# A change to a kernel

A Trainium2 kernel in Tile. Each change is traced through the code before it is run; then its result is given, and at the end why.

## The inputs

From the reference program:

~~~python
D_MODEL = 1024
BATCH = 1
SEQ = 1024
DEPTH = 2
N_MIXERS = 2
N_ATTN_LAYERS = (DEPTH + 1) // 2
N_SGU_LAYERS = DEPTH // 2
N_HEADS = 16
N_KV_HEADS = 4
HEAD_DIM = 64
Q_PER_KV = N_HEADS // N_KV_HEADS
WINDOW = 128
BLOCK = 128
Q_DIM = N_HEADS * HEAD_DIM
KV_DIM = N_KV_HEADS * HEAD_DIM
QKV_DIM = Q_DIM + 2 * KV_DIM
ALIBI_MAX_BIAS = 8.0
CHUNK = 128
SGU_HALF = 3 * D_MODEL
N_SGU_GROUPS = 8
SGU_GROUP_DIM = SGU_HALF // N_SGU_GROUPS
D_FF = 2816
CONV_WIDTH = 3
EPS = 1e-6
kernel_name = "hybrid_swa_sgu_convffn_trunk"
_drawn_inputs = setup_inputs
def setup_inputs(seed: int = 0) -> dict:
    key = jax.random.key(seed)
    ks = jax.random.split(key, 24)
    f32 = jnp.float32
    def nrm(k, shape, scale):
        return jax.random.normal(k, shape, f32) * scale
    nA, nB = N_ATTN_LAYERS, N_SGU_LAYERS
    return {
        "x": nrm(ks[0], (BATCH, SEQ, D_MODEL), 1.0),
        "attn_w_qkv": nrm(ks[1], (nA, D_MODEL, QKV_DIM), D_MODEL ** -0.5),
        "attn_b_qkv": nrm(ks[2], (nA, QKV_DIM), 0.02),
        "attn_sinks": nrm(ks[3], (nA, N_HEADS), 1.0),
        "attn_w_o": nrm(ks[4], (nA, Q_DIM, D_MODEL), Q_DIM ** -0.5),
        "attn_b_o": nrm(ks[5], (nA, D_MODEL), 0.02),
        "sgu_w_in": nrm(ks[6], (nB, D_MODEL, 2 * SGU_HALF), D_MODEL ** -0.5),
        "sgu_ln_g": 1.0 + nrm(ks[7], (nB, SGU_HALF), 0.05),
        "sgu_ln_b": nrm(ks[8], (nB, SGU_HALF), 0.02),
        "sgu_w_s": nrm(ks[9], (nB, N_SGU_GROUPS, CHUNK, CHUNK), CHUNK ** -0.5),
        "sgu_b_s": 1.0 + nrm(ks[10], (nB, N_SGU_GROUPS, CHUNK), 0.05),
        "sgu_w_out": nrm(ks[11], (nB, SGU_HALF, D_MODEL), SGU_HALF ** -0.5),
        "ffn_w_in": nrm(ks[12], (DEPTH, D_MODEL, 2 * D_FF), D_MODEL ** -0.5),
        "ffn_conv_w": nrm(ks[13], (DEPTH, CONV_WIDTH, D_FF), CONV_WIDTH ** -0.5),
        "ffn_conv_b": nrm(ks[14], (DEPTH, D_FF), 0.02),
        "ffn_w_out": nrm(ks[15], (DEPTH, D_FF, D_MODEL), D_FF ** -0.5),
        "norm_mix_pre": 1.0 + nrm(ks[16], (DEPTH, D_MODEL), 0.05),
        "norm_mix_post": 1.0 + nrm(ks[17], (DEPTH, D_MODEL), 0.05),
        "norm_ffn_pre": 1.0 + nrm(ks[18], (DEPTH, D_MODEL), 0.05),
        "norm_ffn_post": 1.0 + nrm(ks[19], (DEPTH, D_MODEL), 0.05),
    }
def setup_inputs(seed=0):
    import zlib
    import numpy as np
    out = dict(_drawn_inputs(seed))
    spreads = {}
    factors = {'sgu_ln_g': 3.713, 'sgu_ln_b': 21.816, 'ffn_conv_b': 3.548, 'sgu_b_s': 4.823}
    for name, (base, spread) in spreads.items():
        noise = np.random.default_rng([zlib.crc32(name.encode()), seed]).standard_normal(out[name].shape)
        drawn = base * np.exp(spread * noise) if base else spread * noise
        out[name] = __import__('jax').numpy.asarray(drawn.astype(out[name].dtype))
    for name, factor in factors.items():
        out[name] = (out[name] * factor).astype(out[name].dtype)
    return out
~~~

## The kernel

This version passes the check below. Parts that the changes do not touch are left out, as marked.

~~~python
from collections import deque
from contextlib import ExitStack
import concourse.bass as bass
import concourse.tile as tile
from concourse import mybir
from concourse.masks import make_identity
from concourse._compat import with_exitstack
F32 = mybir.dt.float32
F32R = mybir.dt.float32r
AF = mybir.ActivationFunctionType
ALU = mybir.AluOpType
P = 128
D = 1024
S = 1024
KC = D // P
NT = S // P
HALF = 512
NHEAD = 16
QD = 1024
KVD = 256
HD = 64
SGH = 3072
NG = 8
DFF = 2816
EPS = 1e-6
NEG = -1.0e30
GRP = 2
PLAIN_FFN = 1
PLAIN_V = 2
V = lambda nc: nc.vector
G = lambda nc: nc.gpsimd
EN = dict(t1=V, t2=V, t3=G, t4=G)
LOP = 3
@with_exitstack
def trunk_kernel(
    ctx: ExitStack,
    tc: tile.TileContext,
    x, w_qkv, b_qkv, sinks, w_o, b_o,
    sw_in, ln_g, ln_b, w_s, b_s, sw_out,
    fw_in, conv_w, conv_b, fw_out,
    n_mix_pre, n_mix_post, n_ffn_pre, n_ffn_post,
    out,
):
    nc = tc.nc
    x = x[0]
    out = out[0]
    const = ctx.enter_context(tc.tile_pool(name="const", bufs=1))
    hp = ctx.enter_context(tc.tile_pool(name="hp", bufs=1))
    accp = ctx.enter_context(tc.tile_pool(name="accp", bufs=NT))
    rawp = ctx.enter_context(tc.tile_pool(name="rawp", bufs=2))
    wp = ctx.enter_context(tc.tile_pool(name="wp", bufs=8))
    tap = ctx.enter_context(tc.tile_pool(name="tap", bufs=8))
    work = ctx.enter_context(tc.tile_pool(name="work", bufs=3))
    xnp = ctx.enter_context(tc.tile_pool(name="xnp", bufs=4))
    gainp = ctx.enter_context(tc.tile_pool(name="gainp", bufs=1))
    tiny = ctx.enter_context(tc.tile_pool(name="tiny", bufs=4))
    dram = ctx.enter_context(tc.tile_pool(name="dram", bufs=1, space=bass.MemoryType.DRAM))
    psum = ctx.enter_context(tc.tile_pool(name="psum", bufs=4, space=bass.MemoryType.PSUM))
    pso = ctx.enter_context(tc.tile_pool(name="pso", bufs=2, space=bass.MemoryType.PSUM))
    pst = ctx.enter_context(tc.tile_pool(name="pst", bufs=2, space=bass.MemoryType.PSUM))
    def mm_bank():
        return psum.tile([P, HALF], F32, name="mm", tag="mm")
    def out_bank():
        return pso.tile([P, HALF], F32, name="ob", tag="ob")
    def tr_bank():
        return pst.tile([P, HALF], F32, name="tb", tag="tb")
    ident = const.tile([P, P], F32, name="ident")
    make_identity(nc, ident)
    mhalf = const.tile([P, NT], F32, name="mhalf")
    nc.gpsimd.memset(mhalf, -0.5)
    def columns(name, rows):
        stage = work.tile([P, D], F32, name="stage", tag="work")
        n = 0
        for r in rows:
            dst = stage[n:n + r.shape[0], :P]
            if len(r.shape) == 3:
                dst = dst.rearrange("r (i d) -> r i d", i=r.shape[1])
            nc.sync.dma_start(out=dst, in_=r)
            n += r.shape[0]
        t = mm_bank()
        nc.tensor.transpose(out=t[:, :n], in_=stage[:n, :P], identity=ident[:n, :n])
        sb = const.tile([P, n], F32, name=name)
        nc.scalar.copy(out=sb, in_=t[:, :n])
        return sb
    cws, lncols = [], []
    def bcast(name, row, n, pool):
        t = pool.tile([P, n], F32, name=name, tag=name)
        nc.sync.dma_start(out=t, in_=row.partition_broadcast(P))
        return t
    lo_turn = [0]
    def unit(src_aps, shape):
        raw = rawp.tile(shape, F32, name="raw", tag="raw")
        for sl, src in src_aps:
            nc.sync.dma_start(out=raw[sl], in_=src)
        hi = wp.tile(shape, F32R, name="whi", tag="w")
        lo = wp.tile(shape, F32R, name="wlo", tag="w")
        nc.scalar.copy(out=hi, in_=raw)
        lo_turn[0] += 1
        eng = nc.gpsimd if lo_turn[0] % LOP == 0 else nc.vector
        eng.tensor_tensor(out=lo, in0=raw, in1=hi.bitcast(F32), op=ALU.subtract)
        return hi, lo
    ALLS = (slice(None),)
    def in_unit(w, col):
        return unit([(ALLS, w[:, col:col + P].rearrange("(c p) n -> p c n", p=P))], [P, KC, P])
    def out_unit(src_aps):
        return unit(src_aps, [P, D])
    def passes(hi, lo, mhi, mlo):
        return ((hi, mhi), (hi, mlo), (lo, mhi))
    def in_proj(wu, h, half, parts=1):
        ps = mm_bank()
        m = HALF // parts
        for i in range(parts):
            cs = slice(i * m, (i + 1) * m)
            n = 0
            for k in range(KC):
                for a, b in passes(*wu, *h[half]):
                    nc.tensor.matmul(ps[:, cs], a[:, k, :], b[:, k, cs], start=n == 0, stop=n == 3 * KC - 1)
                    n += 1
        return ps
    def half_of(i):
        return slice(i * HALF, (i + 1) * HALF)
    def tok(t):
        return slice(t * P, (t + 1) * P)
    def split_act(pool, src, half_cols):
        hi = pool.tile([P, half_cols], F32R, name="ahi", tag="act")
        lo = pool.tile([P, half_cols], F32R, name="alo", tag="act")
        nc.scalar.copy(out=hi, in_=src)
        nc.vector.tensor_tensor(out=lo, in0=src, in1=hi.bitcast(F32), op=ALU.subtract)
        return hi, lo
    def rstd_of(ss, scale, n=1):
        r = tiny.tile([P, n], F32, name="rstd", tag="rstd")
        nc.gpsimd.tensor_scalar(out=r, in0=ss, scalar1=scale, scalar2=EPS, op0=ALU.mult, op1=ALU.add)
        nc.gpsimd.tensor_tensor(out=r, in0=r, in1=mhalf[:, :n], op=ALU.pow)
        return r
    def rms(src, junk):
        ss = tiny.tile([P, 1], F32, name="ss", tag="ss")
        if len(junk.shape) == 3:
            src = src.rearrange("p (k q) -> p k q", q=P)
        nc.scalar.activation(junk, src, AF.Square, accum_out=ss)
        return rstd_of(ss, 1.0 / D)
    def new_half(i):
        return (hp.tile([P, KC, HALF], F32R, name=f"hhi{i}", tag=f"hhi{i}"),
                hp.tile([P, KC, HALF], F32R, name=f"hlo{i}", tag=f"hlo{i}"))
    deferred = deque()
    def poke(keep=0):
        if len(deferred) > keep:
            deferred.popleft()()
    def flush(keep=0):
        while len(deferred) > keep:
            poke(keep)
    def new_xn():
        flush(3)
        return xnp.tile([P, D], F32, name="xn", tag="xn")
    def h_slots(h, t):
        if len(h) == t // 4:
            h.append(new_half(t // 4))
        return [a[:, :, tok(t % 4)] for a in h[t // 4]]
    def pre_norm(xt, xn, g, h, t):
        hhi, hlo = h_slots(h, t)
        r = rms(xt, hlo)
        nc.vector.scalar_tensor_tensor(out=xn, in0=xt, scalar=r, in1=g, op0=ALU.mult, op1=ALU.mult)
        def transposes():
            for q in range(2):
                tp = tr_bank().rearrange("p (k q) -> p k q", q=P)
                ks = slice(4 * q, 4 * q + 4)
                for k in range(4):
                    nc.tensor.transpose(out=tp[:, k, :], in_=xn[:, tok(4 * q + k)], identity=ident)
                nc.scalar.copy(out=hhi[:, ks], in_=tp)
                nc.vector.tensor_tensor(out=hlo[:, ks], in0=tp, in1=hhi.bitcast(F32)[:, ks], op=ALU.subtract)
        deferred.append(transposes)
    class Sub:
        def __init__(self, x_src, x_dst, g_post, g_pre, bias=None):
            self.x_src, self.x_dst = x_src, x_dst
            self.acc = [None] * NT
            self.bias = bias
            self.gpost = bcast("gpost", g_post, D, gainp)
            self.gpre = None if g_pre is None else bcast("gpre", g_pre, D, gainp)
            self.h = []
            self.banks = 0
        def bank(self):
            self.banks += 1
            return out_bank() if self.bias is not None or self.banks % 3 == 0 else mm_bank()
        def xtile(self, t):
            if self.gpre is not None:
                xt = work.tile([P, D], F32, name="xt", tag="work")
            else:
                if t % 4 == 0:
                    self.xh = [hp.tile([P, 2, D], F32, name="xh", tag=tag) for tag in
                               (("hhi0", "hlo0") if t == 0 else ("hhi1", "hlo1"))]
                xt = self.xh[t // 2 % 2][:, t % 2, :]
            nc.sync.dma_start(out=xt, in_=self.x_src[tok(t), :])
            return xt
        def add(self, chunks, t, last):
            first = self.acc[t] is None
            final = self.gpre is None
            if last:
                xt, y = self.xtile(t), new_xn()
                junk = new_xn() if final else h_slots(self.h, t)[0]
                ss = tiny.tile([P, 2], F32, name="ss2", tag="ss2")
            if first:
                self.acc[t] = accp.tile([P, D], F32, name="acc", tag="acc")
                if self.bias is not None:
                    nc.sync.dma_start(out=self.acc[t], in_=self.bias.partition_broadcast(P))
            for nh in range(2):
                acc = self.acc[t][:, half_of(nh)]
                ps = self.bank()
                n, end = 0, 3 * len(chunks) - 1
                for ahi, alo, whi, wlo in chunks:
                    for a, b in passes(ahi, alo, whi, wlo):
                        nc.tensor.matmul(ps, a, b[:, half_of(nh)], start=n == 0, stop=n == end)
                        n += 1
                if first and self.bias is None:
                    nc.scalar.copy(out=acc, in_=ps)
                else:
                    nc.vector.tensor_tensor(out=acc, in0=ps, in1=acc, op=ALU.add)
                if last:
                    if final:
                        nc.scalar.activation(junk[:, half_of(nh)], acc, AF.Square, accum_out=ss[:, nh:nh + 1])
                    else:
                        nc.scalar.activation(junk[:, 4 * nh:4 * nh + 4, :], acc.rearrange("p (k q) -> p k q", q=P),
                                             AF.Square, accum_out=ss[:, nh:nh + 1])
                    nc.gpsimd.tensor_tensor(out=y[:, half_of(nh)], in0=acc, in1=self.gpost[:, half_of(nh)], op=ALU.mult)
            if last:
                ms = tiny.tile([P, 2], F32, name="ms", tag="ms")
                nc.vector.tensor_scalar(out=ms[:, 0:1], in0=ss[:, 0:1], scalar1=1.0 / D, scalar2=EPS,
                                        op0=ALU.mult, op1=ALU.add)
                nc.vector.scalar_tensor_tensor(out=ms[:, 1:2], in0=ss[:, 1:2], scalar=1.0 / D, in1=ms[:, 0:1],
                                               op0=ALU.mult, op1=ALU.add)
                r = tiny.tile([P, 1], F32, name="rstd", tag="rstd")
                nc.gpsimd.tensor_tensor(out=r, in0=ms[:, 1:2], in1=mhalf[:, :1], op=ALU.pow)
                for cs in ([half_of(0), half_of(1)] if final else [slice(0, D)]):
                    nc.vector.scalar_tensor_tensor(out=xt[:, cs], in0=y[:, cs], scalar=r, in1=xt[:, cs],
                                                   op0=ALU.mult, op1=ALU.add)
                    nc.sync.dma_start(out=self.x_dst[tok(t), cs], in_=xt[:, cs])
                if not final:
                    pre_norm(xt, y, self.gpre, self.h, t)
    def attention(x_src, x_dst, g_in, g_post, g_pre):
        with tc.tile_pool(name="attn", bufs=1) as ap, tc.tile_pool(name="attn2", bufs=2) as ap2, \
                tc.tile_pool(name="aact", bufs=4) as aact:
            h = []
            xts = []
            def load_x(t):
                xt = accp.tile([P, D], F32, name="x0", tag="acc")
                nc.sync.dma_start(out=xt, in_=x_src[tok(t), :])
                xts.append(xt)
            load_x(0)
            gin = bcast("gpre", g_in, D, gainp)
            load_x(1)
            pre_norm(xts[0], new_xn(), gin, h, 0)
            wv = [unit([(ALLS, w_qkv[0, half_of(kk), QD + KVD:].rearrange("(c p) n -> p c n", p=P))],
                       [P, 4, KVD]) for kk in range(2)]
            pre_norm(xts[1], new_xn(), gin, h, 1)
            vb = work.tile([P, D], F32, name="vb", tag="work")[:, :KVD]
            nc.sync.dma_start(out=vb, in_=b_qkv[0, QD + KVD:].partition_broadcast(P))
            qrow = b_qkv[0, 0:QD].rearrange("(p i r d) -> p r i d", p=2, i=2, r=4)
            cols = columns("att_cols", [b_qkv[0, QD:QD + KVD].rearrange("(c d) -> c d", d=P)] +
                           [qrow[p] for p in range(2)])
            kb = ap.tile([P, 2], F32, name="kb")
            nc.vector.tensor_scalar(out=kb, in0=cols[:, 0:2], scalar1=HD ** -0.5, scalar2=None, op0=ALU.mult)
            sk = bcast("sk", sinks[0], NHEAD, ap)
            dist = ap.tile([P, 2 * P], F32, name="dist")
            nc.gpsimd.iota(dist, pattern=[[-1, 2 * P]], base=P, channel_multiplier=1,
                           allow_small_or_imprecise_dtypes=True)
            nc.gpsimd.affine_select(out=dist, in_=dist, compare_op=ALU.is_ge, fill=-NEG, base=P,
                                    pattern=[[-1, 2 * P]], channel_multiplier=1)
            nc.gpsimd.affine_select(out=dist, in_=dist, compare_op=ALU.is_ge, fill=-NEG, base=-1,
                                    pattern=[[1, 2 * P]], channel_multiplier=-1)
            vt2 = [tap.tile([P, 4, KVD], F32, name="vt", tag="ta") for _ in range(2)]
            vt = [vt2[t // 4][:, t % 4, :] for t in range(NT)]
            def v_proj(t):
                ps = mm_bank()
                hhi, hlo = h[t // 4]
                sl = tok(t % 4)
                n = 0
                for k in range(KC):
                    for a, b in passes(hhi, hlo, *wv[k // 4]):
                        nc.tensor.matmul(ps[:, :KVD], a[:, k, sl], b[:, k % 4, :], start=n == 0, stop=n == 23)
                        n += 1
                nc.vector.tensor_tensor(out=vt[t], in0=ps[:, :KVD], in1=vb, op=ALU.add)
            keys = [[tap.tile([P, S], F32R, name="keys", tag="ta") for _ in range(2)] for _ in range(2)]
            ku, qu = {}, {}
            qs = [tap.tile([P, 2, HALF], F32R, name="qt", tag="ta") for _ in range(2)]
            def side(i):
                return slice(i * HD, (i + 1) * HD)
            def heads(c):
                return 8 * (c // 4) + c % 4, 8 * (c // 4) + 4 + c % 4
            def k_proj(p, half):
                if half == 0:
                    ku[p] = in_unit(w_qkv[0], QD + p * P)
                ps = in_proj(ku[p], h, half)
                kt = ap.tile([P, HALF], F32, name="kt")
                nc.scalar.activation(kt, ps, AF.Identity, bias=kb[:, p:p + 1], scale=HD ** -0.5)
                cs = half_of(half)
                for i in range(2):
                    own, other = side(i), side(1 - i)
                    khi, klo = keys[i]
                    nc.scalar.copy(out=khi[own, cs], in_=kt[own])
                    nc.vector.tensor_tensor(out=klo[own, cs], in0=kt[own], in1=khi.bitcast(F32)[own, cs],
                                            op=ALU.subtract)
                    for z in keys[i]:
                        z = z.bitcast(F32)
                        nc.sync.dma_start(out=z[other, cs], in_=z[own, cs])
            def q_proj(c, half):
                if half == 0:
                    qu[c] = unit([((slice(None), slice(None), slice(i * HD, (i + 1) * HD)),
                                   w_qkv[0, :, hd * HD:(hd + 1) * HD].rearrange("(c p) n -> p c n", p=P))
                                  for i, hd in enumerate(heads(c))], [P, KC, P])
                ps = in_proj(qu[c], h, half)
                lo = ap2.tile([P, HALF], F32R, name="qlo")
                for i in range(2):
                    own, other = side(i), side(1 - i)
                    q = qs[half][:, i, :]
                    nc.scalar.activation(q[own], ps[own], AF.Identity, bias=cols[own, 2 + c:3 + c])
                    nc.vector.scalar_tensor_tensor(out=lo[own], in0=ps[own], scalar=cols[own, 2 + c:3 + c],
                                                   in1=q.bitcast(F32)[own], op0=ALU.add, op1=ALU.subtract)
                    nc.sync.dma_start(out=q.bitcast(F32)[other], in_=lo.bitcast(F32)[own])
            def keys0(b, n):
                return P if 2 * b + n == 0 else 0
            bias, kept = {}, {}
            def scores(c, b):
                p, r = c // 4, c % 4
                if b == 0:
                    bias[c] = ap2.tile([P, 2, 2 * P], F32, name="bias")
                    for i in range(2):
                        nc.vector.tensor_scalar(out=bias[c][:, i, :], in0=dist,
                                                scalar1=-(2.0 ** (-8.0 * (heads(c)[i] + 1) / NHEAD)),
                                                scalar2=None, op0=ALU.mult)
                sp = [tr_bank().rearrange("p (i k) -> p i k", i=2) for _ in range(2)]
                for n in range(2):
                    t = 2 * b + n
                    seen = slice(max(t - 1, 0) * P, (max(t - 1, 0) + 2) * P)
                    for i in range(2):
                        for m, k in enumerate(keys[i]):
                            nc.tensor.matmul(sp[n][:, i, :], qs[b // 2][:, i, tok(t % 4)], k[:, seen],
                                             start=m == 0, stop=m == 1)
                pr = xnp.tile([P, D], F32, name="pr", tag="xn").rearrange("p (i n k) -> p i n k", i=2, n=2)
                mx = tiny.tile([P, 2, 2], F32, name="mx", tag="mx")
                for i in range(2):
                    for n in range(2):
                        k0 = keys0(b, n)
                        nc.vector.tensor_tensor_reduce(
                            out=pr[:, i, n, k0:], in0=sp[n][:, i, :2 * P - k0], in1=bias[c][:, i, k0:],
                            op0=ALU.add, op1=ALU.max, scale=1.0, scalar=NEG, accum_out=mx[:, i, n:n + 1])
                skb = sk[:, 8 * p + r:8 * p + r + 5:4].unsqueeze(2).broadcast_to([P, 2, 2])
                nm = tiny.tile([P, 2, 2], F32, name="nm", tag="nm")
                nc.vector.tensor_tensor(out=mx, in0=mx, in1=skb, op=ALU.max)
                nc.vector.tensor_scalar(out=nm, in0=mx, scalar1=-1.0, scalar2=None, op0=ALU.mult)
                es = tiny.tile([P, 2, 2], F32, name="es", tag="es")
                nc.vector.tensor_tensor(out=es, in0=skb, in1=mx, op=ALU.subtract)
                den = tiny.tile([P, 2, 2], F32, name="den", tag="den")
                nc.scalar.activation(es, es, AF.Exp)
                for i in range(2):
                    for n in range(2):
                        k0 = keys0(b, n)
                        nc.scalar.activation(pr[:, i, n, k0:], pr[:, i, n, k0:], AF.Exp,
                                             bias=nm[:, i, n:n + 1], accum_out=den[:, i, n:n + 1])
                nc.vector.tensor_tensor(out=den, in0=den, in1=es, op=ALU.add)
                nc.vector.reciprocal(out=den, in_=den)
                for i in range(2):
                    for n in range(2):
                        k0 = keys0(b, n)
                        nc.vector.tensor_scalar(out=pr[:, i, n, k0:], in0=pr[:, i, n, k0:],
                                                scalar1=den[:, i, n:n + 1], scalar2=None, op0=ALU.mult)
                return pr
            def values(c, b, pr):
                p = c // 4
                pt = work.tile([P, D], F32, name="pt", tag="work").rearrange("p (n k i q) -> p n k i q", n=2, k=2, i=2)
                for n in range(2):
                    k0 = keys0(b, n) // P
                    tp = mm_bank().rearrange("p (k i q) -> p k i q", k=2, i=2)
                    for kb in range(k0, 2):
                        for i in range(2):
                            nc.tensor.transpose(out=tp[:, kb, i, :], in_=pr[:, i, n, tok(kb)], identity=ident)
                    nc.scalar.copy(out=pt[:, n, k0:], in_=tp[:, k0:])
                po = mm_bank().rearrange("p (n i q) -> p n i q", n=2, i=2)
                for n in range(2):
                    k0 = keys0(b, n) // P
                    for kb in range(k0, 2):
                        nc.tensor.matmul(po[:, n], vt[2 * b + n - 1 + kb][:, p * P:(p + 1) * P],
                                         pt[:, n, kb], start=kb == k0, stop=kb == 1)
                if c % 2 == 0:
                    if b == 0:
                        kept[c] = [wp.tile([P, NT, P], F32R, name="akept", tag="w") for _ in range(2)]
                    ahi, alo = (a[:, 2 * b:2 * b + 2, :] for a in kept[c])
                else:
                    ahi = aact.tile([P, 2, P], F32R, name="ahi", tag="act")
                    alo = aact.tile([P, 2, P], F32R, name="alo", tag="act")
                for i in range(2):
                    rows = slice(i * HD, (i + 1) * HD)
                    nc.scalar.copy(out=ahi[rows], in_=po[rows, :, i, :])
                    nc.vector.tensor_tensor(out=alo[rows], in0=po[rows, :, i, :], in1=ahi.bitcast(F32)[rows],
                                            op=ALU.subtract)
                return ahi, alo
            for t in range(2, NT):
                load_x(t)
            for t in range(NT):
                if t + 2 < NT:
                    pre_norm(xts[t + 2], new_xn(), gin, h, t + 2)
                poke()
                v_proj(t)
                if t % 4 == 3:
                    k_proj(0, t // 4)
                    q_proj(0, t // 4)
            cws.extend(columns(f"cw{i}", [conv_w[i].rearrange("k (c d) -> (k c) d", d=P),
                                          conv_b[i].rearrange("(c d) -> c d", d=P)]) for i in range(2))
            lncols.append(columns("lncol", [v[0].rearrange("(c d) -> c d", d=P) for v in (ln_g, ln_b)]))
            sub = Sub(x_src, x_dst, g_post, g_pre, bias=b_o[0])
            items = [(c, b) for c in range(8) for b in range(NT // 2)]
            probs, acts, wo = {}, {}, {}
            LAG = 1
            for i in range(len(items) + LAG + 1):
                if i < len(items):
                    c, b = items[i]
                    probs[i] = scores(c, b)
                    if c == 3 and b >= 2:
                        k_proj(1, b - 2)
                    if c < 7 and b % 2 == 1:
                        q_proj(c + 1, b // 2)
                j = i - LAG
                if 0 <= j < len(items):
                    acts[j] = values(*items[j], probs.pop(j))
                j -= 1
                if 0 <= j < len(items):
                    c, b = items[j]
                    if b == 0:
                        wo[c] = out_unit([((slice(n * HD, (n + 1) * HD),), w_o[0, hd * HD:(hd + 1) * HD, :])
                                          for n, hd in enumerate(heads(c))])
                    ahi, alo = acts.pop(j)
                    if c % 2 == 0:
                        continue
                    for n in range(2):
                        t = 2 * b + n
                        parts = [(ahi[:, n, :], alo[:, n, :], *wo[c])]
                        if c - 1 in kept:
                            parts.insert(0, tuple(a[:, t, :] for a in kept[c - 1]) + wo[c - 1])
                        sub.add(parts, t, c == 7)
            return sub.h
    H4 = KC // 2
    def sub_(out, a, b, eng=None):
        (eng or nc.vector).tensor_tensor(out=out, in0=a, in1=b, op=ALU.subtract)
    def add_(out, a, b, eng=None):
        (eng or nc.vector).tensor_tensor(out=out, in0=a, in1=b, op=ALU.add)
    class Blocks:
        def __init__(self, h):
            self.h = h
            self.t = {}
        def steps(self):
            (h0, l0), (h1, l1) = self.h
            def f(t):
                return t.bitcast(F32)
            for name, pool, tag in (("T2", tap, "ta"), ("T1", tap, "ta"), ("T3", accp, "acc"), ("T4", accp, "acc")):
                self.t[name] = [[pool.tile([P, 2, HALF], F32R, name=name, tag=tag) for _ in range(2)]
                                for _ in range(2)]
            def split(name, q, t):
                hi, lo = (x[q] for x in self.t[name])
                nc.scalar.copy(out=hi, in_=t)
                sub_(lo, t, f(hi), EN.get('l'+name[1], V)(nc))
            def temp():
                return work.tile([P, 2, HALF], F32, name="tsum", tag="work")
            for q in range(2):
                ka, kb = slice(2 * q, 2 * q + 2), slice(H4 + 2 * q, H4 + 2 * q + 2)
                t3 = temp()
                sub_(t3, f(h1)[:, kb], f(h1)[:, ka], EN['t3'](nc))
                add_(t3, t3, f(l1)[:, kb], EN['t3'](nc))
                sub_(t3, t3, f(l1)[:, ka], EN['t3'](nc))
                yield
                t1 = temp()
                sub_(t1, f(h1)[:, ka], f(h0)[:, ka], EN['t1'](nc))
                add_(t1, t1, f(l1)[:, ka], EN['t1'](nc))
                yield
                sub_(t1, t1, f(l0)[:, ka], EN['t1'](nc))
                yield
                t2 = temp()
                sub_(t2, f(h1)[:, kb], t1, EN['t2'](nc))
                yield
                add_(t2, t2, f(l1)[:, kb], EN['t2'](nc))
                split("T2", q, t2)
                split("T1", q, t1)
                yield
                split("T3", q, t3)
                yield
                t4 = temp()
                sub_(t4, f(h0)[:, kb], t2, EN['t4'](nc))
                yield
                add_(t4, t4, f(l0)[:, kb], EN['t4'](nc))
                split("T4", q, t4)
                yield
        def __getitem__(self, name):
            if name in self.t:
                hi, lo = self.t[name]
                return lambda k: (hi[k // 2][:, k % 2, :], lo[k // 2][:, k % 2, :])
            half, k0 = {"B11": (0, 0), "B21": (0, H4), "B12": (1, 0), "B22": (1, H4)}[name]
            hi, lo = self.h[half]
            return lambda k: (hi[:, k0 + k, :], lo[:, k0 + k, :])
    TERMS = (("A11", "B11"), ("S2", "T2"), ("A12", "B21"), ("S1", "T1"), ("S3", "T3"), ("S4", "B22"), ("A22", "T4"))
    def weight_sums(a11, a12, a21, a22, s1, s2, s3, s4, split):
        first = split(a11)
        add_(s1, a21, a22)
        sub_(s2, s1, a11)
        out = [first, split(s2), split(a12), split(s1)]
        sub_(s3, a11, a21)
        out.append(split(s3))
        sub_(s4, a12, s2)
        out.append(split(s4))
        out.append(split(a22))
        return out
    def split_eng():
        lo_turn[0] += 1
        return nc.gpsimd if lo_turn[0] % LOP == 0 else nc.vector
    def pair_unit(w, c0, c1):
        raws = []
        for col in (c0, c1):
            raw = rawp.tile([P, KC, P], F32, name="raw", tag="raw")
            nc.sync.dma_start(out=raw, in_=w[:, col:col + P].rearrange("(c p) n -> p c n", p=P))
            raws.append(raw)
        sa = xnp.tile([P, 2, H4, P], F32, name="sums", tag="xn")
        sb = xnp.tile([P, 2, H4, P], F32, name="sums", tag="xn")
        def split(src):
            t = wp.tile([P, 2, H4, P], F32R, name="wsum", tag="w")
            nc.scalar.copy(out=t[:, 0], in_=src)
            sub_(t[:, 1], src, t.bitcast(F32)[:, 0], split_eng())
            return t
        return weight_sums(raws[0][:, :H4], raws[0][:, H4:], raws[1][:, :H4], raws[1][:, H4:],
                           sa[:, 0], sa[:, 1], sb[:, 0], sb[:, 1], split)
    def chain(products, p1, u2, u4, a, b, c, out):
        go = iter(products)
        next(go)(a, True)
        nc.scalar.copy(out=p1, in_=a)
        yield
        next(go)(b, True)
        add_(u2, b, p1)
        yield
        next(go)(a, False)
        out(0, 0, a, None)
        yield
        next(go)(b, False)
        add_(u4, b, p1)
        yield
        next(go)(c, True)
        out(1, 1, c, u4)
        yield
        next(go)(b, False)
        out(0, 1, b, p1)
        yield
        next(go)(c, False)
        out(1, 0, c, u2)
        yield
    def pair_chain(ws, blocks, out):
        def product(wsum, name):
            def go(bank, first):
                n = 0
                for k in range(H4):
                    for x, y in passes(wsum[:, 0, k, :], wsum[:, 1, k, :], *blocks[name](k)):
                        nc.tensor.matmul(bank, x, y, start=first and n == 0, stop=n == 3 * H4 - 1,
                                         skip_group_check=True)
                        n += 1
            return go
        pu = gainp.tile([P, 2, HALF], F32, name="pu", tag="gpost")
        u2 = gainp.tile([P, 2, HALF], F32, name="u2", tag="gpre")[:, 0]
        a, b, c = out_bank(), mm_bank(), mm_bank()
        yield from chain([product(w, t[1]) for w, t in zip(ws, TERMS)], pu[:, 0], u2, pu[:, 1], a, b, c, out)
    def out_phase(nchunk, ad, w_out, make_sub):
        sub = make_sub()
        groups = [range(j, min(j + GRP, nchunk)) for j in range(0, nchunk, GRP)]
        def chunk(j, tiles=None):
            res = []
            for n, src in enumerate((ad[j], w_out[tok(j), :])):
                raw = rawp.tile([P, D], F32, name="raw", tag="raw")
                nc.sync.dma_start(out=raw, in_=src)
                if tiles is None:
                    pool, tag = ((tap, "ta"), (wp, "w"))[n]
                    hi, lo = (pool.tile([P, D], F32R, name="ohl", tag=tag) for _ in range(2))
                else:
                    hi, lo = tiles[2 * n:2 * n + 2]
                nc.scalar.copy(out=hi, in_=raw)
                sub_(lo, raw, hi.bitcast(F32), split_eng())
                res += [hi, lo]
            return res
        def tile_(units, t, last):
            sub.add([(ahi[:, tok(t)], alo[:, tok(t)], whi, wlo) for ahi, alo, whi, wlo in units], t, last)
        for group in groups[:-3]:
            units = [chunk(j) for j in group]
            for t in range(NT):
                tile_(units, t, False)
        tail = []
        for g, group in enumerate(groups[-3:]):
            if g == 0:
                spare = [hp.tile([P, 4, D], F32R, name="spare", tag=tag) for tag in ("hhi1", "hlo1")]
                tail.append([chunk(j, [s[:, i] for i in range(4)]) for s, j in zip(spare, group)])
            else:
                tail.append([chunk(j) for j in group])
            for t in range(NT // 2):
                tile_(tail[-1], t, g == 2)
        for g in range(3):
            for t in range(NT // 2, NT):
                tile_(tail[g], t, g == 2)
                poke(1)
        return sub.h
    def run(gen, *background):
        for _ in gen:
            poke()
            for b in background:
                next(b, None)
    def ffn(layer, h, make_sub):
        nfc = DFF // P
        ad = dram.tile([nfc, P, S], F32, name=f"ad{layer}")
        cw = cws[layer]
        gu, uu, gs = {}, {}, {}
        def tap_w(k, j):
            return cw[:, k * nfc + j:k * nfc + j + 1]
        def new_gs(j):
            gs[j] = gsp.tile([P, 2 + S], F32, name="gs")
            nc.gpsimd.memset(gs[j][:, 0:2], 0.0)
        def conv(j, cv, t0, n):
            nc.scalar.activation(cv, gs[j][:, 2 + t0:2 + t0 + n], AF.Copy, scale=tap_w(2, j))
            for k in (1, 0):
                nc.vector.scalar_tensor_tensor(out=cv, in0=gs[j][:, k + t0:k + t0 + n], scalar=tap_w(k, j),
                                               in1=cv, op0=ALU.mult, op1=ALU.add)
            nc.scalar.activation(cv, cv, AF.Gelu_apprx_tanh, bias=tap_w(3, j))
        with tc.tile_pool(name="gsp", bufs=2) as gsp, tc.tile_pool(name="cvp", bufs=3) as cvp:
            def part(j, half, parts):
# ... lines 622 to 628 left out
                cv = cvp.tile([P, HALF], F32, name="cv")
# ... lines 630 to 645 left out
            for j in range(2 * PLAIN_FFN, nfc, 2):
                cv = {}
                def g_out(i, jj, ps, rest):
                    dst = gs[j + i][:, 2 + jj * HALF:2 + (jj + 1) * HALF]
                    if rest is None:
                        nc.scalar.copy(out=dst, in_=ps)
                    else:
                        add_(dst, ps, rest)
                    if i != jj:
                        cv[i] = work.tile([P, S], F32, name="cv", tag="work")
                        conv(j + i, cv[i], 0, S)
                def u_out(i, jj, ps, rest):
                    dst = cv[i][:, half_of(jj)]
                    if rest is not None:
                        add_(rest, ps, rest)
                        ps = rest
                    nc.vector.tensor_tensor(out=dst, in0=ps, in1=dst, op=ALU.mult)
                    if i != jj:
                        nc.sync.dma_start(out=ad[j + i], in_=cv[i])
# ... lines 665 to 671 left out
    def sgu(h, make_sub):
        nb = SGH // HALF
        nj = SGH // P
        vd = dram.tile([S, SGH], F32, name="vd")
        ad = dram.tile([nj, P, S], F32, name="ads")
        mv = const.tile([P, NT, 2], F32, name="mv")
        rv = const.tile([P, NT], F32, name="rv")
        NQ = HALF // 2
        with tc.tile_pool(name="vsp", bufs=2) as vsp, tc.tile_pool(name="vst", bufs=1) as vst:
            st = vst.tile([P, NT, 2 * nb, 6], F32, name="st")
            blocks = None
            for n in range(PLAIN_V):
                wu = []
                for k2 in range(KC // 2):
                    wu.append(unit([(ALLS, sw_in[0, 2 * k2 * P:(2 * k2 + 2) * P, SGH + n * HALF:SGH + (n + 1) * HALF]
                                     .rearrange("(c p) n -> p c n", p=P))], [P, 2, HALF]))
                    if n:
                        if k2 == 0:
                            banks = [mm_bank() for _ in range(4)] + [out_bank() for _ in range(2)] + \
                                [tr_bank() for _ in range(2)]
                        v_part(h, wu[-1], banks, k2, range(NT))
                        for _ in range(6):
                            next(bs, None)
                if n == 0:
# ... lines 696 to 702 left out
                    for k2 in range(KC // 2):
                        v_part(h, wu[k2], banks, k2, range(4, NT))
                    blocks = Blocks(h)
                    bs = blocks.steps()
                for t in range(NT):
                    vs = vsp.tile([P, HALF], F32, name="vs")
# ... lines 709 to 713 left out
            def raw_block(n, i, k, pool, tag):
                t = pool.tile([P, H4, NQ], F32, name="rawv", tag=tag)
                c = SGH + n * HALF + i * NQ
                nc.sync.dma_start(out=t, in_=sw_in[0, half_of(k), c:c + NQ].rearrange("(c p) n -> p c n", p=P))
                return t
            def split(src):
                hi = wp.tile([P, H4, NQ], F32R, name="vhi", tag="w")
                lo = wp.tile([P, H4, NQ], F32R, name="vlo", tag="w")
                nc.scalar.copy(out=hi, in_=src)
                sub_(lo, src, hi.bitcast(F32), split_eng())
                return hi, lo
            for n in range(PLAIN_V, nb):
                a11 = raw_block(n, 0, 0, rawp, "raw")
# ... lines 727 to 729 left out
                sums = [work.tile([P, H4, NQ], F32, name="sums", tag="work") for _ in range(4)]
                ws = weight_sums(a11, a12, a21, a22, *sums, split)
                def product(w, name):
                    def go(bank, first):
                        for r in range(2):
                            for q in range(2):
                                m = 0
                                for k in range(H4):
                                    bh, bl = (x[:, tok(2 * r + q)] for x in blocks[name](k))
                                    for x, y in passes(bh, bl, w[0][:, k, :], w[1][:, k, :]):
                                        nc.tensor.matmul(bank[r][:, q * NQ:(q + 1) * NQ], x, y,
                                                         start=first and q == 0 and m == 0, stop=m == 3 * H4 - 1,
                                                         skip_group_check=True)
                                        m += 1
                    return go
                def v_out(r, i, jj, ps, rest):
                    if rest is None:
                        rest = vsp.tile([P, HALF], F32, name="vs")
                        nc.scalar.activation(rest, ps, AF.Gelu_apprx_tanh)
                    else:
                        add_(rest, ps, rest)
                        nc.scalar.activation(rest, rest, AF.Gelu_apprx_tanh)
                    t = 4 * jj + 2 * r
# ... lines 753 to 761 left out
                p1 = vsp.tile([P, 2, HALF], F32, name="p1")
                u2 = gainp.tile([P, 2, HALF], F32, name="u2", tag="gpost")
                u4 = gainp.tile([P, 2, HALF], F32, name="u4", tag="gpre")
                go = [product(w, t[1]) for w, t in zip(ws, TERMS)]
                def each(f):
                    for r in range(2):
                        f(r)
                go[0](a, True)
                each(lambda r: nc.scalar.copy(out=p1[:, r], in_=a[r]))
                go[1](b, True)
                each(lambda r: add_(u2[:, r], b[r], p1[:, r]))
                go[2](a, False)
                each(lambda r: v_out(r, 0, 0, a[r], None))
                go[3](b, False)
                each(lambda r: add_(u4[:, r], b[r], p1[:, r]))
                go[4](c, True)
                each(lambda r: v_out(r, 1, 1, c[r], u4[:, r]))
                go[5](b, False)
                each(lambda r: v_out(r, 0, 1, b[r], p1[:, r]))
                go[6](c, False)
                each(lambda r: v_out(r, 1, 0, c[r], u2[:, r]))
            for t in range(NT):
                nc.vector.bn_aggr(out=mv[:, t, :], in_=st[:, t, :, :])
            nc.gpsimd.tensor_scalar(out=rv, in0=mv[:, :, 1], scalar1=EPS, scalar2=None, op0=ALU.add)
            nc.gpsimd.tensor_tensor(out=rv, in0=rv, in1=mhalf, op=ALU.pow)
        with tc.tile_pool(name="sgu", bufs=1) as sp, tc.tile_pool(name="wsp", bufs=2) as wsp, \
                tc.tile_pool(name="vnp", bufs=3) as vnp, tc.tile_pool(name="sgp", bufs=3) as sgp:
            lncol = lncols[0]
            ones = sp.tile([P, P], F32, name="ones")
            nc.gpsimd.memset(ones, 1.0)
            def group_weights(g):
                bs = wsp.tile([P, P], F32, name="bs")
                nc.sync.dma_start(out=bs, in_=b_s[0, g].partition_broadcast(P))
                ws = wsp.tile([P, P], F32, name="ws")
                nc.sync.dma_start(out=ws, in_=w_s[0, g])
                nc.gpsimd.affine_select(out=ws, in_=ws, compare_op=ALU.is_ge, fill=0.0, base=0,
                                        pattern=[[-1, P]], channel_multiplier=1)
                tp = tr_bank()
                nc.tensor.transpose(out=tp[:, :P], in_=ws, identity=ident)
                wst = wsp.tile([P, P], F32, name="wst")
# ... lines 802 to 804 left out
                rs = wsp.tile([P, P], F32, name="rs")
# ... lines 806 to 808 left out
            def need(j):
                for g in range(j // 3, (min(j + 1, nj - 1)) // 3 + 1):
                    if g not in gws:
                        gws[g] = group_weights(g)
            def needs(j):
                yield
                need(j)
                yield
            need(0)
            for j in range(0, nj, 2):
                ws = pair_unit(sw_in[0], j * P, (j + 1) * P)
                ut = {}
                for i in range(2):
                    wst, rs, bs = gws[(j + i) // 3]
                    tb[i] = sgp.tile([P, P], F32, name="tb")
                    nc.vector.scalar_tensor_tensor(out=tb[i], in0=rs, scalar=lncol[:, nj + j + i:nj + j + i + 1],
                                                   in1=bs, op0=ALU.mult, op1=ALU.add)
                def v_norm(i, jj):
                    vn = vnp.tile([P, 4, P], F32, name="vn")
                    nc.sync.dma_start(out=vn, in_=vd[half_of(jj), tok(j + i)].rearrange("(t p) d -> p t d", p=P))
                    for t in range(4):
                        tt = 4 * jj + t
                        nc.gpsimd.tensor_scalar(out=vn[:, t, :], in0=vn[:, t, :], scalar1=mv[:, tt, 0:1],
                                                scalar2=rv[:, tt:tt + 1], op0=ALU.subtract, op1=ALU.mult)
                    return vn
                def u_out(i, jj, ps, rest):
                    if i not in ut:
                        ut[i] = work.tile([P, S], F32, name="ut", tag="work")
                    dst = ut[i][:, half_of(jj)]
                    if rest is not None:
                        add_(rest, ps, rest)
                        ps = rest
                    nc.scalar.activation(dst, ps, AF.Gelu_apprx_tanh)
# ... lines 842 to 849 left out
                    if i != jj:
                        nc.sync.dma_start(out=ad[j + i], in_=ut[i])
                run(pair_chain(ws, blocks, u_out), iter([None] if j + 2 >= nj else needs(j + 2)))
        return out_phase(nj, ad, sw_out[0], make_sub)
    def v_part(h, wu, banks, k2, tiles):
        for t in tiles:
            hhi, hlo = h[t // 4]
            for kk in range(2):
                k = 2 * k2 + kk
                for m, (a, b) in enumerate(passes(hhi, hlo, *wu)):
                    nc.tensor.matmul(banks[t], a[:, k, tok(t % 4)], b[:, kk, :], start=k == 0 and m == 0,
                                     stop=k == KC - 1 and m == 2)
    xs = [dram.tile([S, D], F32, name=f"xs{i}") for i in range(3)]
    h = attention(x, xs[0], n_mix_pre[0], n_mix_post[0], n_ffn_pre[0])
    h = ffn(0, h, lambda: Sub(xs[0], xs[1], n_ffn_post[0], n_mix_pre[1]))
    h = sgu(h, lambda: Sub(xs[1], xs[2], n_mix_post[1], n_ffn_pre[1]))
    ffn(1, h, lambda: Sub(xs[2], out, n_ffn_post[1], None))
_INS = ["x", "attn_w_qkv", "attn_b_qkv", "attn_sinks", "attn_w_o", "attn_b_o",
        "sgu_w_in", "sgu_ln_g", "sgu_ln_b", "sgu_w_s", "sgu_b_s", "sgu_w_out",
        "ffn_w_in", "ffn_conv_w", "ffn_conv_b", "ffn_w_out",
        "norm_mix_pre", "norm_mix_post", "norm_ffn_pre", "norm_ffn_post"]
_OUT = (1, S, D)
def kernel(**inputs):
# ... lines 873 to 877 left out
    for name in _INS:
        a = _np.ascontiguousarray(inputs[name])
        arrays[f"in_{name}"] = a
        args.append(nc.dram_tensor(f"in_{name}", a.shape, mybir.dt.from_np(a.dtype), kind="ExternalInput").ap())
    args.append(nc.dram_tensor("out_x", _OUT, F32, kind="ExternalOutput").ap())
# ... lines 883 to 887 left out
~~~

## The check

Each version is built for the chip and then run in the instruction-level simulator with its race detector on. The run must end, and the outputs must be finite and agree with the reference within bounds. A version can fail by a data race, a semaphore race, a deadlock, NaN or inf, wrong values, a read of memory that it has not written, or a refusal by the build. The simulator fills memory that was never written with NaN and refuses most reads of bytes that still belong to an earlier tile. Tile gives a tile its slot at its first write; tiles of one tag take their slots in the order in which the code first writes them, while other ready work may be reordered; a deadlock over slots is found when the kernel is built.

## Change 1, to the kernel above

~~~diff
--- before.py
+++ after.py
@@ -31,6 +31,7 @@
 G = lambda nc: nc.gpsimd
 EN = dict(t1=V, t2=V, t3=G, t4=G)
 LOP = 3
+FT = ([0, 1, 2, 3, 4], [5], [6, 7])
 @with_exitstack
 def trunk_kernel(
     ctx: ExitStack,
@@ -250,7 +251,7 @@
             wv = [unit([(ALLS, w_qkv[0, half_of(kk), QD + KVD:].rearrange("(c p) n -> p c n", p=P))],
                        [P, 4, KVD]) for kk in range(2)]
             pre_norm(xts[1], new_xn(), gin, h, 1)
-            vb = work.tile([P, D], F32, name="vb", tag="work")[:, :KVD]
+            vb = ap.tile([P, KVD], F32, name="vb")
             nc.sync.dma_start(out=vb, in_=b_qkv[0, QD + KVD:].partition_broadcast(P))
             qrow = b_qkv[0, 0:QD].rearrange("(p i r d) -> p r i d", p=2, i=2, r=4)
             cols = columns("att_cols", [b_qkv[0, QD:QD + KVD].rearrange("(c d) -> c d", d=P)] +
@@ -393,7 +394,7 @@
                 return ahi, alo
             for t in range(2, NT):
                 load_x(t)
-            for t in range(NT):
+            def token_tile(t):
                 if t + 2 < NT:
                     pre_norm(xts[t + 2], new_xn(), gin, h, t + 2)
                 poke()
@@ -401,6 +402,9 @@
                 if t % 4 == 3:
                     k_proj(0, t // 4)
                     q_proj(0, t // 4)
+            first_tiles = FT
+            for t in first_tiles[0]:
+                token_tile(t)
             cws.extend(columns(f"cw{i}", [conv_w[i].rearrange("k (c d) -> (k c) d", d=P),
                                           conv_b[i].rearrange("(c d) -> c d", d=P)]) for i in range(2))
             lncols.append(columns("lncol", [v[0].rearrange("(c d) -> c d", d=P) for v in (ln_g, ln_b)]))
@@ -411,6 +415,9 @@
             for i in range(len(items) + LAG + 1):
                 if i < len(items):
                     c, b = items[i]
+                    if 0 < i < len(first_tiles):
+                        for t in first_tiles[i]:
+                            token_tile(t)
                     probs[i] = scores(c, b)
                     if c == 3 and b >= 2:
                         k_proj(1, b - 2)
~~~

### Trace

1. The hunks, in order.
 - `FT = ([0, 1, 2, 3, 4], [5], [6, 7])`: plain Python lists.
 - `vb`: leaves `work` (tag "work", [P, D] sliced) and becomes its own [P, 256] F32 tile in `ap`, 1 KiB per partition.
 - The loop body becomes `token_tile(t)`. It touches tags "xn", "tb", "mm", the h halves, `vt`, `keys`, `qs` and, at t = 3, two units of tag "w".
 - `for t in first_tiles[0]`: tiles 0 to 4 run before `cws`, `lncols` and `Sub`.
 - In the items loop, tile 5 runs at i=1 and tiles 6 and 7 at i=2, each before `scores`.

2. `vb`. The DMA writes all 256 columns before `v_proj(0)` reads `in1=vb`. The name is unique in `ap`, which stays open through the items. VectorE adds a PSUM input and an SBUF input, as before. Growth is 1 KiB against three full-size "work" buffers left as they were. The total cannot be formed from the printed lines.

3. Does each score have its keys and queries? i=0 is (0,0): tokens 0 and 1, keys of tiles 0 and 1, written by `k_proj(0, 0)` at tile 3. i=1 is (0,1): tokens 2 and 3, keys of tiles 1 to 3, half 0 again. i=2 is (0,2): tokens 4 and 5, keys from tile 3 to 5. Tile 7 has just run `k_proj(0, 1)` and `q_proj(0, 1)`. The data order holds. `values(0,2)` at i=3 reads `vt[3]` to `vt[5]`, all written.

4. The gain tile. `gin` has tag "gpre" in `gainp`, bufs=1, and `Sub` now loads its own `gpre` before tile 5 calls `pre_norm(xts[7], ..., gin, ...)`. Is that a cycle? The new DMA must wait for the slot, hence for that late read of `gin`. That read needs `xts[7]`, an xn slot and the statistic, none of which needs the new `gpre`; its first reader is the c=7 `pre_norm`. The DMA can simply be delayed.

5. Tag "xn", bufs=4. After tile 4 the deferred transposes of 5 and 6 hold two slots. `pr` of (0,0) takes the third and xn of tile 7 the fourth. `poke()` in tile 5 emits the transposes of 5, and `pr` of (0,1) can follow in that slot. `values(0,0)` later releases the first `pr`. No cycle from this tag alone.

6. Tag "acc", bufs=8. Eight `x0` tiles fill it. The first `sub.add` comes at c=1, after the last `pre_norm`. The release precedes the need.

7. Tag "w", bufs=8. `wv` is two units, each hi and lo: 4 tiles. Tile 3 makes `ku[0]` (2) and `qu[0]` (2). The sum is 8, so the pool is full. Last readers: `wv[0]` and `wv[1]` are both read by `v_proj(7)`, since `wv[k // 4]` spans k = 0 to 7; `ku[0]` is read by `k_proj(0, 1)` and `qu[0]` by `q_proj(0, 1)`, both in `token_tile(7)`. No slot is released before tile 7's matmuls, now at i=2.

8. Who asks for a ninth tile before then? At i=1, (c, b) = (0, 1), and `if c < 7 and b % 2 == 1: q_proj(c + 1, b // 2)` calls `q_proj(1, 0)`. With `half == 0` it runs `qu[1] = unit(...)`, whose `nc.scalar.copy(out=hi, in_=raw)` is the first write of a ninth "w" tile. It must wait for tile 7. Before the change, tile 7 preceded every item, so `qu[1]` found its slots released.

9. Could the scheduler run tile 7 past the blocked copy? `in_proj(qu[1], h, 0)` takes `mm_bank()` and its first matmul reads `qu[1]`. In code order this bank of tag "mm" is first written before those of `v_proj(6)`, `v_proj(7)`, `k_proj(0, 1)` and `q_proj(0, 1)`. Tiles of one tag get their first writes in code order, so even with four banks free these later ones cannot start ahead of it.

10. The cycle: the `qu[1]` copy waits for a "w" slot. All eight slots wait for readers in tile 7 (`v_proj(7)`, `k_proj(0, 1)`, `q_proj(0, 1)`). Those wait for their "mm" turn behind `q_proj(1, 0)`, and its matmul waits for `qu[1]`. `values(0,0)` at i=1 also wants two more "w" tiles for `kept[0]`, and it gives none back. No reordering of other ready work releases a slot.

11. Weighing. Data order, `vb`, "xn", "acc" and the delayed `gpre` all hold. The cycle through "w" and "mm" does not depend on timing and would be met when slots are assigned at build, before any value is computed. The partly omitted functions, `add` among them, do not enter it. The forecast is a deadlock found by the build.

Verdict before the run: it deadlocks (chance of passing: 4 in 100).

### Result

The version deadlocked.

~~~text
DeadlockException: Deadlock detected!
Tile bias_1381 (needed by I-1382, InstTensorScalarPtr from kernel.py::326) is waiting for a slot of tag 'bias' (without tag= or offset=, a tile's tag is its name) of pool 'attn2' (bufs=2); all of that tag's slots are held by bias_1005, bias_533.
Tile raw_1096 (needed by I-1097, InstDMACopy from kernel.py::95) is waiting for a slot of tag 'raw' (without tag= or offset=, a tile's tag is its name) of pool 'rawp' (bufs=2); all of that tag's slots are held by raw_649, raw_911.
Tile whi_652 (needed by I-654, InstTensorCopy from kernel.py::98) is waiting for a slot of tag 'w' of pool 'wp' (bufs=8); all of that tag's slots are held by whi_132, whi_138, whi_383, whi_425, wlo_133, wlo_139, wlo_384, wlo_426.
If the tiles on a line above must be live at the same time, raise bufs= for their tag or give some of them another tag.
  line 890, in kernel: with tile.TileContext(nc, schedule_with_timeline_sim=True) as tc:
~~~

## Trying a fix

Steps 7 to 10 found this fault: whi_652, waiting at I-654, is the hi tile of `qu[1]`; the eight listed whi and wlo tiles are `wv`, `ku[0]` and `qu[0]`. Tiles 6 and 7 must move ahead of `q_proj(1, 0)`, so `FT` joins them to tile 5.

~~~diff
--- before.py
+++ after.py
@@ -32,5 +32,5 @@
 EN = dict(t1=V, t2=V, t3=G, t4=G)
 LOP = 3
-FT = ([0, 1, 2, 3, 4], [5], [6, 7])
+FT = ([0, 1, 2, 3, 4], [5, 6, 7])
 @with_exitstack
 def trunk_kernel(
~~~

At i=1 tile 7 now precedes `scores(0, 1)`, `q_proj(1, 0)` and `values(0, 0)`, so all eight "w" slots and the "mm" turns clear before a ninth "w" tile is requested. Item (0, 0) uses no "w" tile. The xn tile of 7 and the later `pr` tiles find transposed slots, and no tile is added. The remaining risk is the 1 KiB of `vb` in a space total not fully printed. Chance of passing: 90 in 100.

The patched version passed the check.

The run confirms that joining tile 7 to tile 5 cures the fault for the check; the patched version was not run on a chip. It gives up deferring tiles 6 and 7 past item (0, 1). "Item (0, 0) uses no "w" tile" is false: `values(0, 0)` makes two for `kept[0]`, and `wo[0]` follows. "Tiles 6 and 7 must move" is too strong: by the same reasoning `q_proj(1, 0)` could be placed after tile 7 instead, though that was not run.

## Why change 1 failed

The deciding rule is the builder's stated one: tiles of one tag are first written in code order, whatever other ready work may be reordered. It makes the "mm" bank of `q_proj(1, 0)` go before those of tiles 6 and 7. Before the change, `for t in range(NT)` ran tile 7 before every item, so the last readers of the full "w" pool came before the next request.

On a chip. The build stops while the instructions are being ordered, so no program exists and nothing reaches a chip.

The trace in hindsight. The forecast was right, by the real cause, and steps 7 to 10 decided it. Step 11 is wrong in one aside: it counts `add` among the partly omitted functions, but `Sub.add` is printed in full. This does not touch the cycle. The message confirms the count in step 7 tile by tile. Step 9's "mm" link rests on the stated order rule and is not printed in the message. The doubts over "xn", "acc" and the delayed `gpre` in steps 4 to 6 are not among the waits listed, and the patched version passed with `vb`, all three pool sizes and the early `Sub` as the change left them.

To carry over. When work is moved later into a loop that also allocates from a full tag, list the last reader of every held slot. Where no other slot of that tag can come free first, a reader that comes after the next request of that tag in the code is safe only if nothing it needs waits for that request, neither its data nor the turn of its own tiles of other tags (here "mm"). The late read of `gin` in step 4 comes after the request for the new `gpre` and meets this condition.
